# A change to a kernel

A Trainium2 kernel in raw Bass. Each change is traced through the code before it is run; then its result is given, and at the end why.

## The inputs

From the reference program:

~~~python
D_MODEL = 1024
BATCH = 1
SEQ = 256
DEPTH = 1
PLE_DIM = 256
MOBA_HEADS = 8
MOBA_HEAD_DIM = D_MODEL // 16
MOBA_WIDTH = MOBA_HEADS * MOBA_HEAD_DIM
MOBA_BLOCK = 256
MOBA_TOPK = 3
MOBA_Q_CHUNK = 64
RET_HEADS = 4
RET_HEAD_DIM = D_MODEL // 8
RET_WIDTH = RET_HEADS * RET_HEAD_DIM
RET_CHUNK = 256
MIX_WIDTH = MOBA_WIDTH + RET_WIDTH
IN_PROJ_WIDTH = 3 * MOBA_WIDTH + 4 * RET_WIDTH
SEQ_PAD_MULTIPLE = 256
D_FF = 2816
CONV_WIDTH = 3
RMS_EPS = 1e-6
GN_EPS = 1e-5
CHUNK = 64
EPS = 1e-6
ROPE_THETA = 10000.0
A_HEADS = 8
A_DK = 64
A_DV = 64
CONV_K = 4
B_HEADS = 8
B_KV_HEADS = 2
B_HD = 64
IDX_HEADS = 8
IDX_HD = 64
TOPK_MAX = 256
N_GROUPS = 4
EXPERTS_PER_GROUP = 4
N_EXPERTS = N_GROUPS * EXPERTS_PER_GROUP
TOPK_IN_GROUP = 2
D_EXPERT = 256
A_QK_W = A_HEADS * A_DK
A_V_W = A_HEADS * A_DV
B_Q_W = B_HEADS * B_HD
B_KV_W = B_KV_HEADS * B_HD
CONV_W = 2 * A_QK_W + A_V_W
D_IN = sum(n for _, n in IN_SPLITS)
_drawn_inputs = setup_inputs
def setup_inputs(seed=0):
    out = dict(first_inputs(seed))
    for name, value in second_inputs(seed + 1).items():
        if name != "x":
            out[name + "_2"] = value
    return out
def setup_inputs(seed=0):
    import zlib
    import numpy as np
    out = dict(_drawn_inputs(seed))
    spreads = {}
    factors = {'ret_norm': 3.156,
     'conv_b': 2.995,
     'ple_norm': 20.898,
     'b_gate_2': 8.0,
     'a_norm_g_2': 13.444,
     'b_router_group_2': 40.295,
     'b_router_expert_2': 20.314,
     'final_norm_g_2': 8.005,
     'norm2_g_2': 3.646}
    for name, (base, spread) in spreads.items():
        noise = np.random.default_rng([zlib.crc32(name.encode()), seed]).standard_normal(out[name].shape)
        drawn = base * np.exp(spread * noise) if base else spread * noise
        out[name] = jnp.asarray(drawn.astype(out[name].dtype))
    for name, factor in factors.items():
        out[name] = (out[name] * factor).astype(out[name].dtype)
    return out
~~~

## The kernel

This version passes the check below. Parts that the changes do not touch are left out, as marked.

~~~python
from contextlib import ExitStack
import numpy as np
import concourse.bass as bass
from concourse import mybir
from concourse.alu_op_type import AluOpType as ALU
F32 = mybir.dt.float32
F32R = mybir.dt.float32r
I32 = mybir.dt.int32
ACT = mybir.ActivationFunctionType
AX_X = mybir.AxisListType.X
P = 128
S = 256
NT = S // P
D = 1024
KD = D // P
# ... lines 16 to 31 left out
ARENA = 18688
ROUND = 1.5 * 2.0 ** 23
TWO_PI = (201 / 32, 1015 / 2 ** 19, 2 * np.pi - 201 / 32 - 1015 / 2 ** 19)
(B_RQ, B_RK, B_RV, B_MQ, B_MK, B_MV, B_RG, B_WOUT) = (0, 1, 2, 3, 4, 5, 6, 7)
# ... lines 36 to 39 left out
B_PLE_GATE = B_PLE_DOWN + 1
B_AZ = B_PLE_GATE + 2
B_IQ = B_AZ + 1
B_KV = B_IQ + 1
B_BQ = B_KV + 1
B_AQ = B_BQ + 1
# ... lines 46 to 82 left out
    for first, width in ((base, ret), (0, moba)):
# ... lines 84 to 130 left out
    return out, np.ascontiguousarray(np.concatenate(smalls, axis=1))
# ... lines 132 to 137 left out
    first, second = [("decay", 0), ("begin", 0)], [("decay", 1), ("begin", 1)]
# ... lines 139 to 165 left out
VEC, VEC_N = columns(("attn_norm", 8), ("ffn_norm", 8), ("ple_norm", 8), ("norm1", 8), ("norm2", 8), ("ret_norm", 4),
# ... lines 167 to 184 left out
def vector_columns(a):
# ... lines 186 to 188 left out
    for name, src in (("attn_norm", a["attn_norm"][0]), ("ffn_norm", a["ffn_norm"][0]), ("ple_norm", a["ple_norm"][0]),
                      ("norm1", a["norm1_g_2"][0]), ("norm2", a["norm2_g_2"][0]), ("ret_norm", a["ret_norm"][0]),
                      ("conv_b", a["conv_b"][0]), ("b_gate", a["b_gate_2"][0])):
# ... lines 192 to 199 left out
    out[:, VEC["inv_freq"]] = np.tile(inv, 4)[:, None]
# ... lines 201 to 228 left out
def program(nc, weights, smalls, x_in, p_in, vec_in, rows, con_in, slot_in, sel_in, pos_in, out):
    ctx = ExitStack()
    with ctx:
        made = {}
        def sem(name):
            if name not in made:
                made[name] = ctx.enter_context(nc.semaphore(name))
            return made[name]
        def sb(name, cols, dt=F32):
            return ctx.enter_context(nc.sbuf_tensor(name, [P, cols], dt))
        raw = sb("raw", RING * QUARTER)
        w_hi = sb("w_hi", RING * QUARTER, F32R)
        w_lo = sb("w_lo", RING * QUARTER, F32R)
        sb("h_before", 48)
# ... lines 243 to 251 stand in the diff
        sm_hi = sb("sm_hi", KD * 44, F32R)
        sm_lo = sb("sm_lo", KD * 44, F32R)
        h_hi, h_lo, g_hi, g_lo = (x[:, :].rearrange("p (k s) -> p k s", s=S) for x in (h_hi, h_lo, g_hi, g_lo))
        p_hi, p_lo = (x[:, :].rearrange("p (k s) -> p k s", s=S) for x in (p_hi, p_lo))
        x_sb = sb("x_sb", NT * D)
        x3 = x_sb[:, :].rearrange("p (t n) -> p t n", t=NT)
        tok_at = nc.sbuf_base
        tok = sb("tok", NT * D)
        tok3 = tok[:, :].rearrange("p (t n) -> p t n", t=NT)
        vec = sb("vec", VEC_N)
        row = sb("row", ROW_N)
        con = sb("con", CON_KEPT)
        stat = sb("stat", 192)
        work_at = nc.sbuf_base
        work = sb("work", ARENA)
# ... lines 267 to 275 left out
        bank = [ctx.enter_context(nc.psum_tensor(f"bank{i}", [P, 512], F32)) for i in range(8)]
        ident = con[:, CON["ident"]]
        final_stat = stat[:, 32:42].rearrange("p (n t) -> p n t", t=NT)
        tile_stat = stat[:, 32:64].rearrange("p (t n) -> p t n", t=NT)
        double_sums = bank[2][:, 0:2 * NT].rearrange("p (t n) -> p t n", t=NT)
        def v(name, i=0, n=1):
            return vec[:, VEC[name].start + i:VEC[name].start + i + n]
# ... lines 283 to 292 left out
        ple3 = ple.rearrange("p (t n) -> p t n", t=NT)
        gain_squares = carve(1536, NT * D)[0].rearrange("p (t n) -> p t n", t=NT)
        cos, sin = carve(ARENA - 512, S, S)
        (angle, turns) = carve(ARENA - 1024, S, S)
# ... lines 297 to 383 left out
        logits, keys, first, second, masked = (routes(64 * i, NT * n) for i, n in enumerate((20, 16, 16, 16, 16)))
# ... lines 385 to 397 left out
        def pair(u):
            return bank[2 * (u % 2)], bank[2 * (u % 2) + 1]
        @block.sync
        def _(sp):
            for t in range(NT):
                sp.dma_start(x3[:, t, :], x_in[t * P:(t + 1) * P, :]).then_inc(sem("x_loaded"), 16)
            def load_half(half, slot):
                src = weights[bass.ds(half, 1), :, :].rearrange("a p n -> (a p) n")
# ... lines 406 to 416 left out
            for h in range(SLOT_HALVES):
# ... lines 418 to 422 left out
                    sp.wait_ge(sem("quarter_done"), 4 * (B_MOE + 2))
# ... lines 424 to 429 left out
                        sp.wait_ge(sem("quarter_done"), N_QUARTERS + freed)
# ... lines 431 to 438 left out
                src = weights[bass.ds(at, 1), :, :].rearrange("a p n -> (a p) n")
                sp.dma_start(slot_raw(h), src).then_inc(sem(f"slot_loaded{h % SLOT_RING}"), 16)
# ... lines 441 to 444 left out
        def _(pool):
            def lo(n, r):
# ... lines 447 to 461 left out
        def _(act_e):
            for dst, src in ((ident, con_in[:, CON["ident"]]), (vec[:, :], vec_in)):
                act_e.dma_start(dst, src).then_inc(sem("first_constants"), 16)
            def load_constants():
                for dst, src in ((con[:, P:CON_KEPT], con_in[:, P:CON_KEPT]), (con1, con_in[:, CON_KEPT:]),
                                 (small_raw[:, :], smalls), (p_raw, p_in)):
                    act_e.dma_start(dst, src).then_inc(sem("constants_loaded"), 16)
                act_e.dma_start(turns.bitcast(I32), pos_in.partition_broadcast(P)).then_inc(sem("positions_loaded"), 16)
# ... lines 470 to 472 left out
            def hi(q, base=0):
                n = base + q
                if isinstance(n, int) and n >= N_QUARTERS:
                    slot_hi_quarter(n - N_QUARTERS)
                    return
                act_e.wait_ge(sem(f"half_loaded{q % RING // 2}"), (base // RING + q // RING + 1) * 16)
                if not isinstance(n, int) or n >= RING:
                    act_e.wait_ge(sem("quarter_done"), n - (RING - 1))
                nc.scalar.activation(w_hi[:, ring(q)], raw[:, ring(q)], ACT.Copy).then_inc(sem("hi_done"), 1)
            def slot_hi_quarter(i):
# ... lines 483 to 486 left out
                act_e.wait_ge(sem("quarter_done"), n - (RING - 1))
                nc.scalar.activation(w_hi[:, ring(n)], slot_quarter(i), ACT.Copy).then_inc(sem("slot_hi_done"), 1)
# ... lines 489 to 501 left out
            def norm_hi(n, gain, ks=range(KD)):
                for k in ks:
                    act_e.wait_ge(sem("norm_turned"), 4 * n + k // 2 + 1)
                    nc.scalar.activation(h_hi[:, k, :], bank[turned_bank(n, k)][:, (k % 2) * S:(k % 2 + 1) * S], ACT.Copy,
                                         scale=v(gain, k)).then_inc(sem("h_hi_done"), 1)
            def raw_hi(ks):
                for k in ks:
                    act_e.wait_ge(sem("raw_turned"), k // 2 + 1)
                    act_e.wait_ge(sem("quarter_done"), 4 * (B_PLE_GATE + 1) + k // 2 + 1)
                    nc.scalar.activation(h_hi[:, k, :], bank[4 + k // 2][:, (k % 2) * S:(k % 2 + 1) * S], ACT.Copy,
                                         scale=v("norm1", k)).then_inc(sem("raw_hi_done"), 1)
            def exp(n):
                p = moba_p[:, n % 2 * 384:(n % 2 + 1) * 384]
                for t, part in ((0, p[:, 0:P]), (1, p[:, P:384])):
                    act_e.wait_ge(sem("negated_ready"), 2 * n + t + 1)
                    i = 2 * (n % HEADS) + t
                    nc.scalar.activation(part, part, ACT.Exp, bias=stat[:, 32 + i:33 + i], scale=-1.0,
                                         accum_out=stat[:, 48 + i:49 + i]).then_inc(sem("p_ready"), 1)
            def p_turned_copy(n):
                act_e.wait_ge(sem("p_turned"), n + 1)
                if n >= 2:
# ... lines 523 to 532 stand in the diff
            second_squares()
            act_e.wait_ge(sem("first_constants"), 32)
            norm_hi(0, "attn_norm", (0, 1))
            hi(0)
            norm_hi(0, "attn_norm", range(2, 6))
            hi(1)
            norm_hi(0, "attn_norm", (6, 7))
            for q in range(2, LEAD):
                hi(q)
            load_constants()
            for q in range(4 * B_WOUT):
                tick = q - 4 * B_MQ
# ... lines 545 to 552 left out
                if slot == HEAD_PAIRS:
                    mix_hi(0, 0)
                    mix_hi(1, 1)
# ... lines 556 to 562 left out
                act_e.wait_ge(sem("quarter_done"), 4 * B_RG + 4)
# ... lines 564 to 592 left out
            def act_hi(i, n_up):
                act_e.wait_ge(sem(f"pair_free{1 - i}"), n_up - i + 10 + 2 * i)
                nc.scalar.copy(g_hi[:, 2 * i:2 * i + 2, :], pair_u[i][1][:, :]).then_inc(sem("act_hi_done"), 1)
# ... lines 596 to 613 left out
            nc.scalar.activation(sin, turns, ACT.Sin, scale=v("turn_sign")).then_inc(sem("rope_tables"), 1)
# ... lines 615 to 624 left out
            def ple_tanh(c, t):
                if c == 0:
                    act_e.wait_ge(sem("quarter_done"), 4 * B_PLE_GATE + 4)
# ... lines 628 to 630 left out
                    act_e.wait_ge(sem("quarter_done"), 4 * B_PLE_GATE + 8)
                gate = pair(22 + c)[t][:, :]
                nc.scalar.activation(gate, gate, ACT.Tanh, scale=stat[:, 26 + t:27 + t]).then_inc(sem("ple_tanh_ready"), 1)
            def gained_squares(t):
                act_e.wait_ge(sem("gained"), t + 1)
                nc.scalar.activation(gain_squares[:, t, 0:512], ple3[:, t, 0:512], ACT.Square, scale=D ** -0.5,
                                     accum_out=tile_stat[:, t, 2:3]).then_inc(sem("tile_squares"), 1)
            def plain_squares(c, t):
                act_e.wait_ge(sem("gained"), NT * c + t + 1)
                of = slice(c * 512, (c + 1) * 512)
                nc.scalar.activation(tok3[:, t, of], pair(22 + c)[t][:, :], ACT.Square, scale=D ** -0.5,
                                     accum_out=tile_stat[:, t, c:c + 1]).then_inc(sem(f"pair_free{c}"), 1)
            def double_root():
                act_e.wait_ge(sem("tile_summed"), 1)
                nc.scalar.activation(tile_stat[:, :, 8:10], double_sums, ACT.Sqrt).then_inc(sem("tile_rooted"), 1)
            def second_normed():
                act_e.wait_ge(sem("roots_halved"), 3)
                nc.scalar.activation(tok3[:, 1, :], ple3[:, 1, :], ACT.Copy, scale=tile_stat[:, 1, 10:11])\
                    .then_inc(sem("x_normed"), 1)
            first = 4 * B_PLE_GATE + LEAD
            for q in range(2, 4):
                hi(first + q)
# ... lines 653 to 655 left out
            for q in range(4, 6):
                hi(first + q)
            for t in range(NT):
                gained_squares(t)
                plain_squares(0, t)
            ple_tanh(1, 0)
            raw_hi(range(4))
# ... lines 663 to 677 stand in the diff
                act_e.wait_ge(sem("quarter_done"), 4 * B_AZ + k // 2 + 1)
                norm_hi(3, "norm1", (k,))
            hi(first + 11)
            for t in range(NT):
                act_e.wait_ge(sem("quarter_done"), 4 * B_AZ + 4)
                nc.scalar.activation(tok3[:, t, 512:D], pair(24)[t][:, :], ACT.Tanh, scale=stat[:, 24 + t:25 + t])\
                    .then_inc(sem("az_tanh_ready"), 1)
            act_e.wait_ge(sem("first_out"), NT)
# ... lines 686 to 692 left out
            def conv2_first(n, dst, fs=range(4)):
                for f in fs:
                    act_e.wait_ge(sem("quarter_done"), 4 * (B_AQ + n) + f // 2 * 2 + 2)
                    nc.scalar.activation(dst[:, f, :], pair(28 + n)[f // 2][:, f % 2 * S:(f % 2 + 1) * S], ACT.Copy,
                                         scale=v("conv_w2", (4 * n + f) * 4 + 3)).then_inc(sem("conv2_first"), 1)
            def silu2(n, src, halves=(0, 1)):
                for i in halves:
                    u = 28 + n
                    act_e.wait_ge(sem(f"pair_free{u % 2}"), 2 * (u // 2) + i + 1)
                    nc.scalar.activation(pair(u)[i][:, :], src[:, 2 * i:2 * i + 2, :], ACT.Tanh, scale=0.5)\
# ... lines 703 to 708 left out
            def gate_tanh(i):
                for f in range(4):
                    act_e.wait_ge(sem("quarter_done"), 4 * (B_GATES + i) + 4)
                    k = 4 * i + f
                    ins = nc.scalar.activation(gates[:, k, :], pair(31 + i)[f // 2][:, f % 2 * S:(f % 2 + 1) * S], ACT.Tanh,
                                               scale=0.5, bias=gate_bias[:, k:k + 1])
# ... lines 715 to 721 left out
            def delta_stage(n, stage, t, g):
                d, first = delta[t][g], 4 + 2 * g
                def copy(dst, src):
                    nc.scalar.copy(dst, src).then_inc(sem(f"delta_scalar{g}"), 1)
# ... lines 726 to 759 left out
            for q in range(4 * B_IQ, 4 * B_WOUT2):
# ... lines 761 to 774 left out
                if tick == 8:
                    act_e.wait_ge(sem("quarter_done"), 4 * B_KV + 4)
                    nc.scalar.copy(bv_raw, pair(26)[1][:, S:2 * S]).then_inc(sem("values_read"), 1)
# ... lines 778 to 787 left out
                if tick == 4 * (B_PROJ - B_IQ) + 2:
                    prepare_root()
                    act_e.wait_ge(sem("other_sums"), 2)
# ... lines 791 to 797 stand in the diff
                        p_turned_copy(HEADS + n)
                if pairs == 0:
# ... lines 800 to 804 left out
                hi(q + LEAD)
# ... lines 806 to 823 left out
                    conv2_first(2, av, (0, 1))
                if tick == HEAD_TICK + HEAD_PAIRS:
# ... lines 826 to 832 stand in the diff
                    merged_hi(q - 4 * (B_PROJ + 1) - 1)
            merged_hi(3)
# ... lines 835 to 837 left out
            for q in range(4 * B_WOUT2, 4 * B_MOE - 1):
                hi(q + LEAD)
            norm_hi(4, "norm2", range(4))
            hi(4 * B_MOE - 1 + LEAD)
# ... lines 842 to 846 left out
            hi(4 * B_MOE + LEAD)
            for t in range(NT):
                act_e.wait_ge(sem("x_normed"), NT * len(NORMED) + t + 1)
                nc.scalar.activation(tok_hi[t], tok3[:, t, :], ACT.Copy).then_inc(sem("tok_hi_done"), 1)
            first = 4 * B_MOE
            for q in range(1, 4):
                hi(first + q + LEAD)
# ... lines 854 to 862 left out
            def slot_h_first(ks):
                for k in ks:
                    act_e.wait_ge(sem("gathered"), k + 1)
                    nc.scalar.activation(slot_hi[:, k, 0:GROUPS, :], bank[4 + k % 4][:, :].rearrange("p (t c) -> p t c", c=P),
                                         ACT.Copy, scale=v("norm2", k)).then_inc(sem("slot_h_hi"), 1)
            slot_h_first(range(4))
            for i in range(DENSE):
                act_e.wait_ge(sem("expert_act_ready"), i + 1)
                nc.scalar.copy(g_hi[:, 2 * i:2 * i + 2, :], e_act[:, i, :]).then_inc(sem("expert_hi_done"), 1)
            slot_h_first(range(4, KD))
            def spare_first(half):
                for k in range(4 * half, 4 * half + 4):
                    act_e.wait_ge(sem("gathered"), KD + half + 1)
                    nc.scalar.activation(slot_hi[:, k, GROUPS, :], bank[half][:, k % 4 * P:(k % 4 + 1) * P], ACT.Copy,
                                         scale=v("norm2", k)).then_inc(sem("slot_h_hi"), 1)
# ... lines 878 to 882 left out
            def turned_copy(s):
                act_e.wait_ge(sem("slot_turned"), s + 1)
                nc.scalar.copy(g_hi[:, 0, 0:P], bank[2][:, 0:P]).then_inc(sem("slot_act_copied"), 1)
                nc.scalar.copy(g_hi[:, 1, 0:P], bank[3][:, 0:P]).then_inc(sem("slot_act_copied"), 1)
# ... lines 887 to 894 left out
                        act_e.wait_ge(sem("quarter_done"), N_QUARTERS + slot_at(s, 5) + 1)
# ... lines 896 to 898 left out
                act_e.wait_ge(sem("quarter_done"), N_QUARTERS + slot_at(s, 3) + 1)
# ... lines 900 to 912 left out
            for c in range(2):
                for t in range(NT):
                    act_e.wait_ge(sem("x_summed"), 8 + NT * c + t + 1)
                    of = slice(c * 512, (c + 1) * 512)
                    nc.scalar.activation(final_squares[:, t, of], x3[:, t, of], ACT.Square, scale=D ** -0.5,
# ... lines 918 to 921 left out
            nc.scalar.activation(tok3[:, 1, :], tok3[:, 1, :], ACT.Copy, scale=final_stat[:, 4, 1:2])\
# ... lines 923 to 926 left out
        def _(pe):
            mm = nc.tensor.matmul
            def three(dst, w, h, start, stop, weight_stationary, in_two=False):
                passes = ((0, 0), (0, 1), (1, 0)) if weight_stationary else ((0, 0), (1, 0), (0, 1))
                for n, (i, j) in enumerate(passes):
                    a, b = (w[i], h[j]) if weight_stationary else (h[j], w[i])
                    if in_two and n == 1:
                        for t in range(NT):
                            c = slice(t * P, (t + 1) * P)
                            mm(dst[:, c], a, b[:, c], start=False, stop=False, skip_group_check=True)
# ... lines 937 to 943 stand in the diff
                pe.wait_ge(sem("lo_done"), n + 1)
            def await_pair(u):
# ... lines 946 to 949 left out
            def feature_quarter(n, q, dst, h=(h_hi, h_lo), norm=None, middle=None, in_two=False):
                if isinstance(n, int) and n == 0:
                    pe.wait_ge(sem("first_low_half"), 1)
                else:
                    await_quarter(n)
                w = [x.rearrange("p (k c) -> p k c", c=P) for x in quarter(q)]
                for k in range(KD):
                    if isinstance(n, int) and n == 0 and k == KD // 2:
                        await_quarter(n)
                    if middle and k == KD // 2:
                        middle()
                    if norm is not None:
                        pe.wait_ge(sem("h_lo_done"), KD * norm + k + 1)
                    ins = three(dst, [x[:, k, :] for x in w], [x[:, k, :] for x in h], k == 0, k == KD - 1, True,
                                in_two and k == 1)
                ins.then_inc(sem("quarter_done"), 1)
            def feature_project(b, u, beside=lambda f: None, norm=None, middle=lambda f: None, bank_free=lambda i: None):
                if b != B_AQ + 2:
                    await_pair(u)
                for f in range(4):
# ... lines 970 to 973 left out
                    feature_quarter(q, q, pair(u)[f // 2][:, f % 2 * S:(f % 2 + 1) * S], norm=None if f else norm,
                                    middle=lambda: middle(f), in_two=q in IN_TWO)
            def token_quarter(q, u, f, h):
                await_quarter(q)
                w = [x.rearrange("p (k c) -> p k c", c=512) for x in quarter(q)]
                for t in range(NT):
                    for j in range(2):
                        k = 2 * f + j
                        ins = three(pair(u)[t][:, :], [x[:, j, :] for x in w],
                                    [x[:, k, t * P:(t + 1) * P] for x in h], k == 0, k == KD - 1, False)
                ins.then_inc(sem("quarter_done"), 1)
            def token_project(b, u, h=(h_hi, h_lo), beside=lambda f: None, norm=None):
                await_pair(u)
                for f in range(4):
                    beside(f)
# ... lines 989 to 1000 stand in the diff
                    ins.then_inc(sem("quarter_done"), 1)
                return ins
# ... lines 1003 to 1011 left out
                ins.then_inc(sem("quarter_done"), 1)
            def turn_half(n, c):
                for k in range(4 * c, 4 * c + 4):
                    for t in range(NT):
                        ins = nc.tensor.transpose(bank[turned_bank(n, k)][:, k % 2 * S + t * P:k % 2 * S + (t + 1) * P],
                                                  x3[:, t, k * P:(k + 1) * P], ident)
                    if k % 2:
                        ins.then_inc(sem("norm_turned"), 1)
            def spread_root(n, to):
                i = ROOT_ROWS.index(n)
                pe.wait_ge(sem("root_widened"), NT * i + NT)
                for t in range(NT):
                    ins = mm(bank[to][:, t * P:(t + 1) * P], root_wide[:, t, :], ident, start=True, stop=True)
# ... lines 1025 to 1032 left out
            def norm_turn(n):
                pe.wait_ge(sem("x_normed"), NT * NORMED.index(n) + NT)
                for k in range(KD):
                    for t in range(NT):
                        ins = nc.tensor.transpose(bank[4 + k // 2][:, k % 2 * S + t * P:k % 2 * S + (t + 1) * P],
                                                  tok3[:, t, k * P:(k + 1) * P], ident)
                    if k % 2:
                        ins.then_inc(sem("norm_turned"), 1)
            def raw_turn(c):
                pe.wait_ge(sem("gained"), NT * c + NT)
                for k in range(4 * c, 4 * c + 4):
                    for t in range(NT):
                        ins = nc.tensor.transpose(bank[4 + k // 2][:, k % 2 * S + t * P:k % 2 * S + (t + 1) * P],
                                                  ple3[:, t, k * P:(k + 1) * P], ident)
                    if k % 2:
                        ins.then_inc(sem("raw_turned"), 1)
# ... lines 1049 to 1173 left out
                    half_quarter(q0 + f, q0 + f, dst[f], range(4, KD), norm).then_inc(sem("quarter_done"), 1)
            def up_block(base, q0, i, free, norm=None):
# ... lines 1176 to 1178 left out
                for f in range(0 if norm is None else 2, 4):
                    if norm is not None and f == 3:
                        spread_root(norm, 4)
                    feature_quarter(base + q0 + f, q0 + f, pair(1 - i)[f // 2][:, f % 2 * S:(f % 2 + 1) * S],
                                    in_two=i == 0 and f == (0 if norm is None else 3))
# ... lines 1184 to 1212 left out
                        ins.then_inc(sem("quarter_done"), 1)
            pe.wait_ge(sem("act_lo_done"), n + 1)
            for c in range(2):
                for k in range(2):
                    await_quarter(q + 2 + k)
                    for t in range(NT):
                        ins = three(bank[4 + 2 * t + c][:, :], [x[:, c * 512:(c + 1) * 512] for x in quarter(q + 2 + k)],
                                    [x[:, k, t * P:(t + 1) * P] for x in (g_hi, g_lo)], False, k == 1, False)
                    if c:
                        ins.then_inc(sem("quarter_done"), 1)
# ... lines 1223 to 1233 left out
            for t in range(NT):
                for f in range(4):
                    if t and f == 1:
                        raw_turn(0)
                    ins = token_half(4 * (B_PLE_GATE + 1) + f, 23, f, t)
# ... lines 1239 to 1252 stand in the diff
                    pe.wait_ge(sem("h_lo_done"), KD * 3 + max(k + 1, 2))
                    c = slice(k * 24, (k + 1) * 24)
# ... lines 1255 to 1502 left out
            for i in range(2):
                feature_project(B_AQ + i, 28 + i, **with_middle(B_AQ + i))
            feature_project(B_AQ + 2, 30, bank_free=q_silu_done, **with_middle(B_AQ + 2))
# ... lines 1506 to 1509 left out
            for i in range(2):
                for f in range(4):
                    q = 4 * (B_PROJ + i) + f
                    second_beside(q - 4 * B_IQ)
# ... lines 1514 to 1523 left out
                    for j in range(2):
                        if j:
# ... lines 1526 to 1532 stand in the diff
                    await_pair(39 + c)
                pe.wait_ge(sem("merged_lo_done"), f + 1)
# ... lines 1535 to 1538 left out
            def first_expert():
# ... lines 1540 to 1547 left out
                def gate(f, ks, first_of_bank=True):
                    await_quarter(q + f)
                    return half_quarter(q + f, q + f, pair(1)[0][:, f * S:(f + 1) * S], ks, 4, first_of_bank)
# ... lines 1551 to 1554 left out
                gate(0, range(4, KD)).then_inc(sem("quarter_done"), 1)
# ... lines 1556 to 1561 left out
                gate(1, range(4, KD)).then_inc(sem("quarter_done"), 1)
                spread_root(4, 7)
            def expert_up(i, beside=None, first=0):
                pe.wait_ge(sem(f"pair_free{1 - i}"), 40 + 2 * i)
                if first:
                    first_expert()
                for f in range(first, 4):
# ... lines 1569 to 1575 stand in the diff
                before, ones = slot_column("before"), slot_column("ones")
                mm(bank[5][:, 0:4], before, group_one[:, 0, :], start=True, stop=True)
                mm(bank[5][:, 4:8], ones, group_one[:, 0, :], start=True, stop=False)
# ... lines 1579 to 1582 left out
            def gather(dst, k, of):
                for t in range(NT):
                    for x in (tok_hi, tok_lo):
                        ins = mm(dst, x[t][:, k * P:(k + 1) * P], one_hot[:, t, of], start=t == 0 and x is tok_hi,
                                 stop=t == 1 and x is tok_lo, skip_group_check=True)
# ... lines 1588 to 1651 left out
                ins.then_inc(sem("quarter_done"), 1)
# ... lines 1653 to 1677 left out
                ins.then_inc(sem("quarter_done"), 1)
# ... lines 1679 to 1707 left out
                        ins.then_inc(sem("quarter_done"), 1)
# ... lines 1709 to 1715 left out
        def _(dve):
            V = nc.vector
            chain = [0]
            def link(ins):
                chain[0] += 1
                ins.then_inc(sem("vector_link"), 1)
                dve.wait_ge(sem("vector_link"), chain[0])
# ... lines 1723 to 1760 left out
            def norm_lo(n, gain, ks=range(KD)):
                for k in ks:
                    dve.wait_ge(sem("h_hi_done"), KD * n + k // 2 * 2 + 2)
                    V.scalar_tensor_tensor(h_lo[:, k, :], bank[turned_bank(n, k)][:, k % 2 * S:(k % 2 + 1) * S], v(gain, k),
                                           h_hi[:, k, :].bitcast(F32), ALU.mult, ALU.subtract)\
                        .then_inc(sem("h_lo_done"), 1)
            def store_scaled(b, u, dst):
                for i in range(2):
                    dve.wait_ge(sem("quarter_done"), 4 * b + 4)
                    V.tensor_tensor(dst[:, 2 * i:2 * i + 2, :], pair(u)[i][:, :].rearrange("p (f s) -> p f s", s=S), root_rows,
                                    ALU.mult).then_inc(sem(f"pair_free{u % 2}"), 1)
            def store_tokens(b, u, dst):
                for t in range(NT):
                    dve.wait_ge(sem("quarter_done"), 4 * b + 4)
                    V.tensor_scalar(dst[:, t, :], pair(u)[t][:, :], stat[:, 4 + t:5 + t], None, ALU.mult)\
# ... lines 1776 to 1782 stand in the diff
                dve.wait_ge(sem("scores_ready"), n + 1)
                if n >= 2:
# ... lines 1785 to 1817 left out
            for hi_, lo_, src in ((p_hi, p_lo, p_raw.rearrange("p (k s) -> p k s", s=S)),
                                  (sm_hi[:, :], sm_lo[:, :], small_raw[:, :])):
                link(V.tensor_copy(hi_, src))
                V.tensor_tensor(lo_, src, hi_.bitcast(F32), ALU.subtract).then_inc(sem("p_split"), 1)
            V.tensor_scalar(gate_bias[:, :], v("b_gate", 0, 2 * KD), 0.5, None, ALU.mult).then_inc(sem("constants_made"), 1)
            V.memset(root_bias[:, 1:2], 4 * RMS_EPS).then_inc(sem("constants_made"), 1)
            store_scaled(B_RK, 1, rk)
# ... lines 1825 to 1837 stand in the diff
            def ret_part(g):
                h, t = g // 2, g % 2
                return bank[6 + h // 2][:, h % 2 * S + t * P:h % 2 * S + (t + 1) * P]
            for tick in range(16):
# ... lines 1842 to 1862 left out
                if tick == 4:
# ... lines 1864 to 1866 left out
                    for g in range(8):
                        h, t = g // 2, g % 2
                        ins = V.tensor_scalar(tok3[:, t, 512 + h * P:512 + (h + 1) * P], ret_part(g), agg[:, g, 0:1],
                                              stat[:, 136 + g:137 + g], ALU.subtract, ALU.mult)
# ... lines 1871 to 1881 left out
                if slot == HEAD_PAIRS:
                    mix_lo(0, 0)
                    mix_lo(1, 1)
            mix_lo(2, 2)
            mix_lo(3, 3)
            for t in range(NT):
                dve.wait_ge(sem("rg_tanh_ready"), t + 1)
                V.scalar_tensor_tensor(rg[:, t, :], rg_tanh[:, t, :], 1.0, pair(6)[t][:, :], ALU.add, ALU.mult)\
                    .then_inc(sem("pair_free0"), 1)
            dve.wait_ge(sem("pair_free0"), 8)
            for t in range(NT):
                V.scalar_tensor_tensor(tok3[:, t, 512:D], tok3[:, t, 512:D], stat[:, 24 + t:25 + t], rg[:, t, :], ALU.mult, ALU.mult)\
# ... lines 1894 to 1899 stand in the diff
                    V.tensor_tensor(x3[:, t, c * 512:(c + 1) * 512], pair(u)[t][:, :], x3[:, t, c * 512:(c + 1) * 512],
                                    ALU.add).then_inc(sem(f"pair_free{u % 2}"), 1)
# ... lines 1902 to 1911 left out
            pair_u = [pair(1), pair(0)]
            def ffn_up(b, i, n_up, f):
                dve.wait_ge(sem("quarter_done"), b + 2)
# ... lines 1915 to 1931 left out
                dve.wait_ge(sem("quarter_done"), b + 4)
# ... lines 1933 to 1935 left out
                V.tensor_tensor(g_lo[:, 2 * i:2 * i + 2, :], pair_u[i][1][:, :].rearrange("p (f s) -> p f s", s=S),
                                g_hi[:, 2 * i:2 * i + 2, :].bitcast(F32), ALU.subtract).then_inc(sem("act_lo_done"), 1)
# ... lines 1938 to 1949 stand in the diff
                link(V.scalar_tensor_tensor(dst, whole, -TWO_PI[2], dst, ALU.mult, ALU.add))
                if shift:
                    link(V.tensor_scalar(dst, dst, shift, None, ALU.add))
# ... lines 1953 to 1957 left out
            for t in range(NT):
                for c in range(2):
                    dve.wait_ge(sem("quarter_done"), 4 * B_PLE_DOWN + 2)
                    V.tensor_copy(ple3[:, t, c * 512:(c + 1) * 512], bank[2 * t + c][:, :])\
                        .then_inc(sem(f"pair_free{t}"), 1)
            for c in range(2):
# ... lines 1964 to 1966 left out
                    dve.wait_ge(sem("quarter_done"), 4 * B_PLE_DOWN + 4)
                for t in range(NT):
                    part = x3[:, t, c * 512:(c + 1) * 512]
# ... lines 1970 to 1974 left out
            def ple_add(c, t):
# ... lines 1976 to 1978 left out
                link(V.scalar_tensor_tensor(gate, gate, 1.0, ple3[:, t, of], ALU.add, ALU.mult))
                link(V.scalar_tensor_tensor(gate, gate, 0.5, x3[:, t, of], ALU.mult, ALU.add))
                V.tensor_tensor(ple3[:, t, of], gate, norm_row[:, of], ALU.mult).then_inc(sem("gained"), 1)
            def gained_squares(t):
                x = ple3[:, t, 512:D]
                dve.wait_ge(sem("pair_free1"), 23)
                link(V.tensor_tensor_reduce(bank[2][:, :], x, x, 1.0 / D, 0.0, ALU.mult, ALU.add, tile_stat[:, t, 3:4]))
            def double_sum():
                x, part = tile_stat, bank[2][:, 4:4 + NT]
# ... lines 1988 to 1993 left out
            def double_norm():
                dve.wait_ge(sem("tile_rooted"), 1)
                rsqrt_in(tile_stat[:, :, 10:12], tile_stat[:, :, 8:10], double_sums)
                V.tensor_scalar(stat[:, 24:26], tile_stat[:, :, 10], 0.5, None, ALU.mult).then_inc(sem("roots_halved"), 1)
                V.tensor_scalar(tok3[:, 0, :], ple3[:, 0, :], tile_stat[:, 0, 10:11], None, ALU.mult).then_inc(sem("x_normed"), 1)
# ... lines 1999 to 2001 left out
            ple_add(1, 0)
            raw_lo(range(4))
# ... lines 2004 to 2016 stand in the diff
                V.scalar_tensor_tensor(az[:, t, :], tok3[:, t, 512:D], 1.0, pair(24)[t][:, :], ALU.add, ALU.mult)\
                    .then_inc(sem("pair_free0"), 1)
# ... lines 2019 to 2044 left out
            def rope_sines(u):
                if u > 25:
                    dve.wait_ge(sem("halves_turned"), 16 * (P // 32) * (u - 25))
                for i in range(2):
                    plain, before_turn, _, sines, _ = rope_part(u, i)
                    dve.wait_ge(sem("quarter_done"), 4 * (B_IQ + u - 25) + 2 * i + 2)
# ... lines 2051 to 2063 left out
            def conv2(n, dst, halves=(0, 1)):
                u = 28 + n
                for half in halves:
                    dve.wait_ge(sem("conv2_first"), 4 * n + (2 * half + 2 if n == 2 else 4))
                    for back in (1, 2, 3):
                        for f in (2 * half, 2 * half + 1):
# ... lines 2070 to 2072 left out
                            src = pair(u)[half][:, f % 2 * S:(f % 2 + 1) * S - back]
# ... lines 2074 to 2086 left out
            def index_add(x):
# ... lines 2088 to 2090 left out
                for odd in range(2):
                    dve.wait_ge(sem("index_relu"), 2 * x + odd + 1)
                    for j, h in enumerate(heads[odd::2]):
                        src, w = bank[index_bank(x) + odd][:, j * keys:(j + 1) * keys], index_w[:, t, h:h + 1]
# ... lines 2095 to 2228 left out
            def old_state(n, c):
                t, rows = c // 2, chunk_rows(c)
                groups = [(g, slice(HD * g, HD * g + HD), sem(f"delta_vector{g}"), bank[4 + 2 * g]) for g in range(2)]
                for g, own, done, cross in groups:
                    dve.wait_ge(sem(f"delta_ready{g}"), n + 1)
                    V.tensor_tensor(four(v_new[rows, g, :]), delta[t][g]["u"][rows, :, :], four(cross[rows, 0:S]),
                                    ALU.subtract).then_inc(done, 1)
# ... lines 2236 to 2286 left out
            conv2(2, av, (1,))
            norm_k(0)
# ... lines 2289 to 2295 stand in the diff
                if n < 2:
                    continue
# ... lines 2298 to 2308 left out
            def project(i, f):
                u = 35 + 2 * i + f // 2
                dve.wait_ge(sem("quarter_done"), 4 * (B_PROJ + i) + f + 1)
                at = 8 * (1 - i) + 2 * f
                x = gates[:, at:at + 2, :]
                V.scalar_tensor_tensor(x, x, 1.0, pair(u)[f % 2][:, :].rearrange("p (f s) -> p f s", s=S),
# ... lines 2315 to 2336 left out
                o = tok3[:, t, 0:512].rearrange("p (h c) -> p h c", c=HD)
                V.tensor_tensor(o, o, spread(o_roots[:, 8 * t:8 * t + 8], HD), ALU.mult).then_inc(sem("o_gated"), 1)
# ... lines 2339 to 2345 stand in the diff
                dve.wait_ge(sem("merged_hi_done"), f + 1)
                V.scalar_tensor_tensor(h_lo[:, 2 * f:2 * f + 2, :], gates[:, 2 * f:2 * f + 2, :], 0.5,
                                       h_hi[:, 2 * f:2 * f + 2, :].bitcast(F32), ALU.mult, ALU.subtract)\
# ... lines 2349 to 2362 left out
            for t in range(NT):
                V.tensor_scalar(tok3[:, t, :], x3[:, t, :], stat[:, 4 + t:5 + t], None, ALU.mult).then_inc(sem("x_normed"), 1)
# ... lines 2365 to 2388 left out
            V.tensor_tensor(group_exp, glog, spread(group_max, 4), ALU.subtract).then_inc(sem("choice_in_ready"), 1)
# ... lines 2390 to 2396 left out
            for t in range(NT):
                dve.wait_ge(sem("tok_hi_done"), t + 1)
                dve.wait_ge(sem("norm_turned"), 20)
                V.tensor_tensor(tok_lo[t], tok3[:, t, :], tok_hi[t].bitcast(F32), ALU.subtract).then_inc(sem("tok_lo_done"), 1)
# ... lines 2401 to 2406 left out
            V.tensor_tensor(second_exp, near_top2, top, ALU.subtract).then_inc(sem("choice_in_ready"), 1)
# ... lines 2408 to 2421 left out
                dve.wait_ge(sem("quarter_done"), 4 * (B_MOE + i) + 2)
# ... lines 2423 to 2450 left out
                dve.wait_ge(sem("quarter_done"), 4 * (B_MOE + i) + 4)
# ... lines 2452 to 2467 left out
            for i in range(DENSE):
                dve.wait_ge(sem("expert_hi_done"), i + 1)
                V.tensor_tensor(g_lo[:, 2 * i:2 * i + 2, :], e_act[:, i, :].rearrange("p (f s) -> p f s", s=S),
                                g_hi[:, 2 * i:2 * i + 2, :].bitcast(F32), ALU.subtract).then_inc(sem("expert_lo_done"), 1)
# ... lines 2472 to 2506 left out
            def y_second(s):
                tile = EXPERT_TILES[s][0]
                for c in range(2):
                    dve.wait_ge(sem("y_hi_done"), 2 * tile + c + 1)
                    V.tensor_tensor(y_lo[:, tile, c * 512:(c + 1) * 512], bank[4 + 2 * (tile % 2) + c][:, :],
                                    y_hi[:, tile, c * 512:(c + 1) * 512].bitcast(F32), ALU.subtract).then_inc(sem("y_lo_done"), 1)
# ... lines 2513 to 2519 left out
                    dve.wait_ge(sem("quarter_done"), N_QUARTERS)
# ... lines 2521 to 2590 left out
~~~

## The check

Each version is built for the chip and then run in the instruction-level simulator with its race detector on. The run must end, and the outputs must be finite and agree with the reference within bounds. A version can fail by a data race, a semaphore race, a deadlock, NaN or inf, wrong values, a read of memory that it has not written, or a refusal by the build. The simulator fills memory that was never written with NaN and refuses most reads of bytes that still belong to an earlier tile.

## Change 1, to the kernel above

~~~diff
--- before.py
+++ after.py
@@ -243,9 +243,9 @@
         h_at = nc.sbuf_base
         h_hi = sb("h_hi", KD * S, F32R)
         h_lo = sb("h_lo", KD * S, F32R)
-        sb("h_behind", 16)
-        g_hi = sb("g_hi", KD * S, F32R)
-        g_lo = sb("g_lo", KD * S, F32R)
+        g_space = sb("g", 16 + 2 * KD * S, F32R)
+        g_hi, g_lo = (g_space[:, 16 + i * KD * S:16 + (i + 1) * KD * S] for i in range(2))
+        mix2_hi, mix2_lo = (g_space[:, i * KD * S:(i + 1) * KD * S].rearrange("p (k s) -> p k s", s=S) for i in range(2))
         p_at = nc.sbuf_base
         p_hi = sb("p_hi", PLE_CHUNKS * S, F32R)
         p_lo = sb("p_lo", PLE_CHUNKS * S, F32R)
@@ -523,10 +523,10 @@
                     act_e.wait_ge(sem("head_stored"), 2 * (n - 1))
                 nc.scalar.copy(moba_pt[:, n % 2 * 384:(n % 2 + 1) * 384], bank[6 + n % 2][:, 0:384])\
                     .then_inc(sem("pt_ready"), 1)
-            def mix_hi(k, n, gain=None):
+            def mix_hi(k, n, gain=None, to=g_hi):
                 act_e.wait_ge(sem("mix_turned"), n // 2 + 1)
                 src = bank[4 + k // 2][:, (k % 2) * S:(k % 2 + 1) * S]
-                nc.scalar.activation(g_hi[:, k, :], src, ACT.Copy, scale=1.0 if gain is None else gain)\
+                nc.scalar.activation(to[:, k, :], src, ACT.Copy, scale=1.0 if gain is None else gain)\
                     .then_inc(sem("mix_hi_done"), 1)
             prepare_root()
             act_e.wait_ge(sem("x_loaded"), 16 * NT)
@@ -663,15 +663,14 @@
             hi(first + 6)
             plain_squares(1, 0)
             ple_tanh(1, 1)
-            for q in range(7, 9):
-                hi(first + q)
+            hi(first + 7)
             prepare_root()
             plain_squares(1, 1)
-            raw_hi((4, 5))
+            raw_hi(range(4, KD))
+            hi(first + 8)
             double_root()
-            raw_hi((6, 7))
+            hi(first + 9)
             second_normed()
-            hi(first + 9)
             for k in range(KD):
                 if k == 6:
                     hi(first + 10)
@@ -791,7 +790,7 @@
                     nc.scalar.activation(stat[:, 96:112], bank[6][:, 0:16], ACT.Sqrt).then_inc(sem("other_roots"), 1)
                 if tick == 4 * (B_PROJ - B_IQ) + 3:
                     for k in range(4):
-                        mix_hi(k, 12 + k, v("a_norm"))
+                        mix_hi(k, 12 + k, v("a_norm"), to=mix2_hi)
                 pairs = tick - HEAD_TICK
                 for n in (2 * pairs - 2, 2 * pairs - 1):
                     if 0 <= n < HEADS:
@@ -826,7 +825,7 @@
                     root()
                 if tick == HEAD_TICK + HEAD_PAIRS + 2:
                     for k in range(4, 8):
-                        mix_hi(k, 4 + k)
+                        mix_hi(k, 4 + k, to=mix2_hi)
                 if tick >= 28 and tick % 4 == 0 and tick < 44:
                     gate_tanh((tick - 28) // 4)
                 if q >= 4 * (B_PROJ + 1) + 1:
@@ -937,7 +936,7 @@
                     else:
                         ins = mm(dst, a, b, start=start and n == 0, stop=stop and n == 2, skip_group_check=True)
                 return ins
-            IN_TWO = (4 * B_MQ + 2, 4 * B_IQ + 1, 4 * B_KV + 1)
+            IN_TWO = (2, 4 * B_MQ + 2, 4 * B_IQ + 1, 4 * B_KV + 1, 4 * B_AQ + 2)
             def quarter(q):
                 return w_hi[:, ring(q)], w_lo[:, ring(q)]
             def await_quarter(n):
@@ -989,12 +988,13 @@
                     if norm is not None:
                         pe.wait_ge(sem("h_lo_done"), KD * norm + 2 * f + 2)
                     token_quarter(4 * b + f, u, f, h)
-            def token_half(q, u, f, t):
+            def token_half(q, u, f, t, rows_ready=lambda k: None):
                 if t == 0:
                     await_quarter(q)
                 w = [x.rearrange("p (k c) -> p k c", c=512) for x in quarter(q)]
                 for j in range(2):
                     k = 2 * f + j
+                    rows_ready(k)
                     ins = three(pair(u)[t][:, :], [x[:, j, :] for x in w],
                                 [x[:, k, t * P:(t + 1) * P] for x in (h_hi, h_lo)], k == 0, k == KD - 1, False)
                 if t:
@@ -1239,14 +1239,15 @@
                 if t == 0:
                     ins.then_inc(sem("tile_ready"), 1)
             await_pair(24)
+            def raw_ready(k):
+                pe.wait_ge(sem("raw_lo_done"), k + 1)
             for f in range(4):
-                pe.wait_ge(sem("raw_lo_done"), 2 * f + 2)
-                for t in range(NT):
-                    if t and f == 1:
-                        raw_turn(1)
-                    if t and f == 3:
-                        norm_turn(3)
-                    token_half(4 * B_AZ + f, 24, f, t)
+                token_half(4 * B_AZ + f, 24, f, 0, raw_ready)
+                if f == 1:
+                    raw_turn(1)
+                if f == 3:
+                    norm_turn(3)
+                token_half(4 * B_AZ + f, 24, f, 1)
             pe.wait_ge(sem("constants_loaded"), 16 * N_CONSTANT_LOADS)
             def small_project():
                 for k in range(KD):
@@ -1526,7 +1527,8 @@
                             delta_slot(2 * (q - 4 * B_IQ) + 1, delta_step)
                         for k in range(4):
                             ins = three(pair(u)[f % 2][:, j * S:(j + 1) * S], [x[:, j, k, :] for x in w],
-                                        [x[:, 4 * (1 - i) + k, :] for x in (g_hi, g_lo)], k == 0, k == 3, True)
+                                        [x[:, 4 * (1 - i) + k, :] for x in (mix2_hi, mix2_lo)], k == 0, k == 3, True,
+                                        (i, f, j, k) in ((0, 0, 0, 1), (0, 3, 0, 1)))
                     ins.then_inc(sem("quarter_done"), 1)
             for n, (c, f) in enumerate(WOUT2_ORDER):
                 if f == 0:
@@ -1569,7 +1571,8 @@
                     q = 4 * (B_MOE + i) + f
                     if f == 3 and beside:
                         beside()
-                    feature_quarter(q, q, pair(1 - i)[f // 2][:, f % 2 * S:(f % 2 + 1) * S])
+                    feature_quarter(q, q, pair(1 - i)[f // 2][:, f % 2 * S:(f % 2 + 1) * S],
+                                    in_two=i == 0 and f == 3)
             def count_tokens():
                 pe.wait_ge(sem("group_ready"), 1)
                 pe.wait_ge(sem("expert_constants"), 48)
@@ -1776,7 +1779,7 @@
                         .then_inc(sem(f"pair_free{u % 2}"), 1)
             def raw_lo(ks):
                 for k in ks:
-                    dve.wait_ge(sem("raw_hi_done"), k // 2 * 2 + 2)
+                    dve.wait_ge(sem("raw_hi_done"), k + 1)
                     V.scalar_tensor_tensor(h_lo[:, k, :], bank[4 + k // 2][:, k % 2 * S:(k % 2 + 1) * S], v("norm1", k),
                                            h_hi[:, k, :].bitcast(F32), ALU.mult, ALU.subtract).then_inc(sem("raw_lo_done"), 1)
             def negate(n, mask):
@@ -1825,13 +1828,13 @@
             for h in range(HEADS):
                 V.tensor_scalar(bias[:, h, :], dist, -(HD ** 0.5) * 2.0 ** (-8.0 * (h + 1) / HEADS), None,
                                 ALU.mult).then_inc(sem("bias_ready"), 1)
-            def mix_lo(k, n, gain=None):
+            def mix_lo(k, n, gain=None, hi=g_hi, lo=g_lo):
                 dve.wait_ge(sem("mix_hi_done"), n // 2 * 2 + 2)
-                src, hi_ = bank[4 + k // 2][:, (k % 2) * S:(k % 2 + 1) * S], g_hi[:, k, :].bitcast(F32)
+                src, hi_ = bank[4 + k // 2][:, (k % 2) * S:(k % 2 + 1) * S], hi[:, k, :].bitcast(F32)
                 if gain is None:
-                    ins = V.tensor_tensor(g_lo[:, k, :], src, hi_, ALU.subtract)
+                    ins = V.tensor_tensor(lo[:, k, :], src, hi_, ALU.subtract)
                 else:
-                    ins = V.scalar_tensor_tensor(g_lo[:, k, :], src, gain, hi_, ALU.mult, ALU.subtract)
+                    ins = V.scalar_tensor_tensor(lo[:, k, :], src, gain, hi_, ALU.mult, ALU.subtract)
                 ins.then_inc(sem("mix_lo_done"), 1)
             dve.wait_ge(sem("bias_ready"), HEADS)
             bn = stat[:, 64:112].rearrange("p (g s) -> p g s", s=6)
@@ -1894,6 +1897,13 @@
                     .then_inc(sem("ret_gated"), 1)
             for k in range(4, 8):
                 mix_lo(k, k, v("ret_norm", k - 4))
+            def whole_turns(dst, shift):
+                link(V.tensor_scalar(dst, angle, 1 / (2 * np.pi), shift, ALU.mult, ALU.add))
+                link(V.tensor_scalar(dst, dst, ROUND, -ROUND, ALU.add, ALU.add))
+            dve.wait_ge(sem("positions_loaded"), 16)
+            link(V.tensor_copy(angle, turns.bitcast(I32)))
+            link(V.tensor_scalar(angle, angle, v("inv_freq"), None, ALU.mult))
+            whole_turns(sin, 0.0)
             def add_pair(done, u, c):
                 for t in range(NT):
                     dve.wait_ge(sem("quarter_done"), done)
@@ -1938,12 +1948,7 @@
             b = 4 * B_FFN
             ffn_up(b, 0, 0, 0)
             ffn_up(b + 4, 1, 1, 2)
-            dve.wait_ge(sem("positions_loaded"), 16)
-            link(V.tensor_copy(angle, turns.bitcast(I32)))
-            link(V.tensor_scalar(angle, angle, v("inv_freq"), None, ALU.mult))
-            for dst, shift in ((sin, 0.0), (cos, 0.25)):
-                link(V.tensor_scalar(dst, angle, 1 / (2 * np.pi), shift, ALU.mult, ALU.add))
-                link(V.tensor_scalar(dst, dst, ROUND, -ROUND, ALU.add, ALU.add))
+            whole_turns(cos, 0.25)
             for dst, whole, shift in ((turns, sin, 0.0), (angle, cos, np.pi / 2)):
                 link(V.scalar_tensor_tensor(dst, whole, -TWO_PI[0], angle, ALU.mult, ALU.add))
                 link(V.scalar_tensor_tensor(dst, whole, -TWO_PI[1], dst, ALU.mult, ALU.add))
@@ -2004,13 +2009,13 @@
             ple_add(1, 1)
             for t in range(NT):
                 gained_squares(t)
+            raw_lo((4, 5))
             double_sum()
-            raw_lo((4, 5))
+            raw_lo((6, 7))
             double_norm()
-            raw_lo((6, 7))
+            for t in range(NT):
+                V.tensor_scalar(x3[:, t, :], ple3[:, t, :], tile_stat[:, t, 11:12], None, ALU.mult).then_inc(sem("first_out"), 1)
             norm_lo(3, "norm1")
-            for t in range(NT):
-                V.tensor_scalar(x3[:, t, :], ple3[:, t, :], tile_stat[:, t, 11:12], None, ALU.mult).then_inc(sem("first_out"), 1)
             for t in range(NT):
                 dve.wait_ge(sem("first_out"), NT)
                 dve.wait_ge(sem("az_tanh_ready"), t + 1)
@@ -2289,7 +2294,7 @@
             norm_k(1)
             silu2(2, av)
             for k in range(4, 8):
-                mix_lo(k, 4 + k)
+                mix_lo(k, 4 + k, hi=mix2_hi, lo=mix2_lo)
             delta_begin(1, 0)
             delta_masks(1)
             for n, (kind, of) in enumerate(DELTA_SLOTS):
@@ -2339,7 +2344,7 @@
             for f in range(2):
                 project(0, f)
             for k in range(4):
-                mix_lo(k, 12 + k, v("a_norm"))
+                mix_lo(k, 12 + k, v("a_norm"), hi=mix2_hi, lo=mix2_lo)
             for f in range(2, 4):
                 project(0, f)
             def merged_low(f):
~~~

### Trace

1. The hunks in order.
- h1: `g_space` replaces `h_behind`, `g_hi` and `g_lo`, and adds shifted views `mix2_hi` and `mix2_lo`.
- h2: ACT `mix_hi` gains `to`.
- h3: the ACT order of `hi`, `raw_hi`, `double_root` and `second_normed` changes.
- h4, h5: second-layer mixes go to `mix2_hi`.
- h6: `IN_TWO` gains quarters 2 and 4*B_AQ+2.
- h7, h8: `token_half` gets `rows_ready`, and the AZ loop waits on `raw_lo_done` per k.
- h9, h10: more two-part passes.
- h11: the `raw_lo` wait on `raw_hi_done` becomes k+1; banks 4..7.
- h12: DVE `mix_lo` gains `hi` and `lo`.
- h13, h14: angle work moves before `add_pair`.
- h15: the order of `raw_lo`, `double_sum`, `double_norm` and `first_out` changes.
- h16, h17: `mix_lo` calls use mix2.

2. h1 sizes. KD*S = 2048. Before: 16+2048+2048 = 4112 columns. After: 16+4096 = 4112. No growth. `g_hi` is columns 16..2063 and `g_lo` 2064..4111, the same offsets as before. `mix2_hi` is 0..2047 and `mix2_lo` 2048..4095. These two are disjoint, but `mix2_lo[:, 0, 0:16]` lies on the tail of `g_hi`. Is a `g` view used while mix2 is live? The printed second-layer writers and readers are all converted: ACT k 0..3 and 4..7, DVE k 0..3 and 4..7, and PE `(mix2_hi, mix2_lo)`. The next printed write that names `g_hi` is `nc.scalar.copy(g_hi[:, 2 * i:2 * i + 2, :], e_act...)` after `expert_act_ready`, which needs expert matmuls issued behind the projections on in-order PE. The views hold. Whether a carved buffer sits at the last or first 16 columns is in left-out lines. `x[:, :].rearrange` works on a slice, and the dtype stays F32R.

3. h6, h9, h10. With `in_two`, n == 1 is split into t = 0 and t = 1, columns 0..127 and 128..255, `start=False, stop=False`. The flag applies at k == 1, so pass n == 0 of k == 0 has already started the group, and each column gets one addition. For the projection, k == 1 of j == 0 has dst `[:, 0:256]`, `b = mix2_lo[:, 5, :]` for i = 0, and width 256. The sum is unchanged. PE writes to one bank complete in program order, so this closes.

4. h7, h8. f = 0: `raw_ready(0)` waits 1, `raw_ready(1)` waits 2. f = 1: 3 and 4, then `raw_turn(1)`, then the t = 1 half. f = 3: 7 and 8, then `norm_turn(3)`. The t = 1 halves read only k values already awaited. `norm_turn(3)` overwrites banks 4..7 after `raw_lo_done` >= 8, and each `raw_lo` follows its own `raw_hi`. So PE writes are ordered after both readers.

5. h3. Can the new order block? `raw_hi(range(4, KD))` needs `quarter_done` up to 4*(B_PLE_GATE+1)+4 and `raw_turned` 4. `raw_turn(1)` needs `gained` >= 4, from `ple_add(1, 1)`, which needs ACT `ple_tanh(1, 1)`, issued before. PE needs `raw_lo_done` >= 4 before `raw_turn(1)`, and DVE `raw_lo(range(4))` precedes. ACT `double_root` waits `tile_summed`. DVE now issues `raw_lo((4, 5))` before `double_sum`, needing `raw_hi_done` 6 at most, and ACT has issued that first. `hi(first + 9)` before `second_normed` waits on a `quarter_done` value that depends on LEAD and RING, which are left out. If LEAD is at most RING-1 it needs at most one AZ quarter, and that one does not need `x_normed`. No cycle appears.

6. h11. Old wait: `k // 2 * 2 + 2`, so k = 0 and k = 1 both wait for 2. New wait: `k + 1`. The source is `bank[4 + k // 2][:, k % 2 * S:...]`, so k = 0 reads bank 4 columns 0..255 and k = 1 reads bank 4 columns 256..511, on all 128 partitions. ACT `raw_hi` reads the same bank: k = 0, then k = 1 right behind. Data is correct, since `raw_hi_done` counts in ACT order. Can DVE k = 0 run beside ACT k = 1?

7. First trip. ACT finishes k = 0, and `raw_hi_done` = 1. Its k = 1 waits are `raw_turned` >= 1 and `quarter_done` >= 4*(B_PLE_GATE+1)+1, both already met by k = 0, so it starts at once on bank 4. DVE k = 0 waits `raw_hi_done` >= 1, passes, and reads bank 4. Is there another ordering? DVE comes from `ple_add(1, 0)`, tied to `ple_tanh(1, 0)`, which ACT issued before `raw_hi(range(4))`. That says nothing of `raw_hi(1)`. DVE may happen to be late here, but no semaphore guarantees it.

8. Middle trip, k = 4. ACT runs `plain_squares(1, 1)`, then `raw_hi(4)` and `raw_hi(5)` on bank 6. DVE `gained_squares` waits `pair_free1` >= 23; the visible ACT increments there come no later than `plain_squares(1, 1)`. Then `raw_lo(4)` waits 5 and reads bank 6 columns 0..255, unordered with ACT's read of columns 256..511. Last pair: k = 6 waits 7 against ACT k = 7 on bank 7. For odd k the wait k+1 equals the old value, so only even k are exposed.

9. Is read against read a conflict? The Trainium skill (PSUM) says two different engines on one bank and quadrant at once collide, ScalarE-read with VectorE-read included and at disjoint columns too. All four quadrants are shared. `norm_lo` and `mix_lo` keep the pairwise waits, but `raw_lo` lost them. Nothing else closes this.

10. h12, h16, h17. `mix_lo` keeps `n // 2 * 2 + 2`; `hi` as a parameter is a local name. k = 4..7 and 0..3 read `mix2_hi` and write `mix2_lo`, matching ACT. Clean.

11. h13, h14. `turns` is read after `positions_loaded` >= 16, every step is linked, and `sin` is filled before its use as `whole`. `cos` is filled later from `angle`, which is not yet altered. The moved writes need the top 1024 columns of `work` free at that point. The layout there is left out, so this stays open.

12. h15. `first_out` writes `x3` before `norm_lo(3)`; the printed earlier reads of `x3` are in `ple_add`, on the same engine. `tile_stat[:, :, 11]` comes from `rsqrt_in`, whose body is left out, though `double_norm` already reads its column 10 directly. ACT's wait for `first_out` comes later and is met. No deadlock.

13. Weighing. The arithmetic is preserved, space is unchanged and no wait cycle was found. The fault met first is ACT `raw_hi(k+1)` beside DVE `raw_lo(k)` in bank 4, or bank 5, 6 or 7, with no semaphore between them. It should be reported as a PSUM bank conflict. The moved angle writes are a second, unproven risk of the same class.

Verdict before the run: it fails with a data race (chance of passing: 13 in 100).

### Result

The version failed with a data race.

~~~text
PsumBankConflict: PSUM bank conflict (core 0): DVE READ(bank4) and the earlier Activation READ(bank4) both use PSUM bank 4, partitions 0-31, and nothing orders them: the earlier instruction is Activation instruction #248 and engine DVE is only synchronized with Activation instructions through #247.
Prior Instruction I-961 : ACT Activation wait:S[quarter_done]>=109 out=[dt.float32r@h_hi_set+256:[[2048, 128], [1, 256]]] in=[dt.float32@bank4_set+256:[[512, 128], [1, 256]], 0, dt.float32@vec_set+25:[[199, 128], [1, 1]], 0] func=ActivationFunctionType.Copy  update:S[raw_hi_done]++1
Current Instruction I-8144 : DVE TensorScalarPtr wait:S[raw_hi_done]>=1 out=[dt.float32r@h_lo_set:[[2048, 128], [1, 256]]] in=[dt.float32@bank4_set:[[512, 128], [1, 256]], dt.float32@vec_set+24:[[199, 128], [1, 1]], dt.float32@h_hi_set:[[2048, 128], [1, 256]]] op0=AluOpType.mult reverse0=False op1=AluOpType.subtract reverse1=False apply_transpose=False is_tensor_scalar_addr=False is_scalar_tensor_tensor=True is_tensor_tensor_scan=False negate_second_output=False  update:S[raw_lo_done]++1
~~~

## Trying a fix

Steps 6 to 9 of the trace found this fault. DVE `raw_lo` k = 0 waits `raw_hi_done` >= 1 and reads bank 4 from column 0, while Activation #248, `raw_hi` k = 1, reads bank 4 from column 256; DVE is synchronized only through #247. The repair restores the pairwise count.

~~~diff
--- before.py
+++ after.py
@@ -1780,5 +1780,5 @@
             def raw_lo(ks):
                 for k in ks:
-                    dve.wait_ge(sem("raw_hi_done"), k + 1)
+                    dve.wait_ge(sem("raw_hi_done"), k // 2 * 2 + 2)
                     V.scalar_tensor_tensor(h_lo[:, k, :], bank[4 + k // 2][:, k % 2 * S:(k % 2 + 1) * S], v("norm1", k),
                                            h_hi[:, k, :].bitcast(F32), ALU.mult, ALU.subtract).then_inc(sem("raw_lo_done"), 1)
~~~

With the pairwise count, DVE starts on a bank only after both ACT reads of it, and ACT never returns to that bank before PE refills it. ACT issues `raw_hi(range(4, KD))` before `double_root`, so the waits for 6 and 8 need nothing from `double_sum`, and no cycle appears. The risks left are the moved angle writes into the top of `work`, the shifted `mix2` views against left-out carvings, and the new order of `first_out`. Chance of passing: 77 in 100.

The patched version passed the check.

The run confirms that the pairwise wait in `raw_lo` lets the version pass the check; the patched version was not run on a chip. The patch cures the fault. It gives up the overlap of `raw_lo` on an even k with `raw_hi` on the odd k of the same bank, while the per-k waits of `raw_ready` stay. The printed `norm_lo` and `mix_lo` already wait in pairs. No run tested any one of the other hunks alone.

## Why change 1 failed

The deciding rule comes from the message and from the Trainium skill's PSUM page: two engines must not touch one bank and quadrant at once, reads against reads included. Before the change, `k // 2 * 2 + 2` protected these lines. Where such reads overlap on a chip, the page reports a `PSUM_COLLISION` error with status 1004 and mostly wrong data for colliding readers. Overlap on a chip here: not run.

The trace in hindsight. Steps 6, 7 and 9 decided it: the new threshold, the ACT read of k = 1 starting beside DVE k = 0, and the read-read rule.

Step 11 overstates one thing: the moved lines write `angle` and `sin`, 2 of the 4 blocks of S columns in the top 1024, while `turns` is only read there and `cos` is still written at the old place. Step 5 rested on unprinted LEAD and RING, steps 2 and 11 on unprinted carves, and step 12 on the unprinted body of `rsqrt_in`. Step 12 is also wrong that the printed earlier reads of `x3` are in `ple_add`: `turn_half` on PE and the addition in `add_pair` on DVE read `x3` too. The patched version keeps these edits and passed, so the check finds no fault in the shifted `g` views, the ACT order or the earlier angle writes. The second risk of step 13, the moved angle writes, is therefore in the patched version and is not a fault to the check. It would also have been an overlap of buffers in SBUF, where `work` lies, and not a PSUM bank conflict.

To carry over. When a change loosens a semaphore threshold between two engines that access PSUM, check which later accesses by the signalling engine, reads and writes alike, fall in the same bank and quadrant, not only whether the needed data is ready.
